# A change to a kernel

A Trainium2 kernel in raw Bass. Each change is traced through the code before it is run; then its result is given, and at the end why.

## The inputs

From the reference program:

~~~python
D_MODEL = 1024
BATCH = 1
SEQ = 256
DEPTH = 2
N_A_LAYERS = DEPTH // 2
N_B_LAYERS = DEPTH - N_A_LAYERS
PLE_DIM = 256
SSM_DIM = D_MODEL
SSM_GROUP_DIM = 16
SSM_GROUPS = SSM_DIM // SSM_GROUP_DIM
SSM_STATE = 64
SSM_CHUNK = 128
N_HEADS = 8
HEAD_DIM = 64
Q_BLOCK = 128
REL_BUCKETS = 32
REL_MAX_EXACT = REL_BUCKETS // 2
REL_MAX_DIST = 128
D_FF = 2816
CONV_WIDTH = 3
NEG_INF = -1e30
EPS = 1e-6
A_HEADS = 8
A_KV_HEADS = 2
A_WIDTH = A_HEADS * HEAD_DIM
A_KV_WIDTH = A_KV_HEADS * HEAD_DIM
IDX_HEADS = 4
IDX_DIM = 64
IDX_SCALE = (IDX_HEADS * IDX_DIM) ** -0.5
TOPK_MAX = 256
POOL_WINDOWS = (2, 4, 8, 16)
POOL_GROUP = 128
POOL_WIDTH = POOL_GROUP * len(POOL_WINDOWS)
EVEN_MIX_WIDTH = A_WIDTH + POOL_WIDTH
EVEN_IN_COLS = A_WIDTH + 2 * A_KV_WIDTH + IDX_HEADS * IDX_DIM + IDX_DIM + IDX_HEADS + POOL_WIDTH
C_HEADS = 16
C_WIDTH = C_HEADS * HEAD_DIM
D_FF_2 = -(-8 * D_MODEL // (3 * 256)) * 256
N_EVEN = (DEPTH + 1) // 2
N_ODD = DEPTH // 2
def setup_inputs(seed=0):
    out = dict(first_inputs(seed))
    for name, value in second_inputs(seed + 1).items():
        if name != "x":
            out[name + "_2"] = value
    return out
def setup_inputs(seed=0):
    import zlib
    import numpy as np
    out = dict(_drawn_inputs(seed))
    spreads = {}
    factors = {'ssm_norm': 3.835,
     'ssm_lambda_re': 8.0,
     'lambda_q1': 3.418,
     'lambda_k1': 4.62,
     'lambda_q2': 2.94,
     'lambda_k2': 4.326,
     'ple_norm': 3.691,
     'ev_q_norm_g_2': 8.0,
     'ev_k_norm_g_2': 8.0}
    for name, (base, spread) in spreads.items():
        noise = np.random.default_rng([zlib.crc32(name.encode()), seed]).standard_normal(out[name].shape)
        drawn = base * np.exp(spread * noise) if base else spread * noise
        out[name] = __import__('jax').numpy.asarray(drawn.astype(out[name].dtype))
    for name, factor in factors.items():
        out[name] = (out[name] * factor).astype(out[name].dtype)
    return out
~~~

## The kernel

This version passes the check below. Parts that the changes do not touch are left out, as marked.

~~~python
import math
from contextlib import ExitStack
import numpy as np
import concourse.bass as bass
from concourse import mybir
P = 128
D = 1024
T = 256
KT = D // P
TT = T // P
FF = 2816
STEPS = FF // (2 * P)
GROUPS, GDIM, STATE = 64, 16, 64
PAIRS = GROUPS // 2
HEADS, HD = 8, 64
SEL = 64
STICKS = 16
# ... lines 18 to 33 left out
UNITS = ["ssm", "s5", "ffn0", "ple0", "kv", "q", "diff", "ffn1", "ple1", "even", "mixed", "ffn2",
         "odd", "stick", "ffn3"]
UNIT = {n: i for i, n in enumerate(UNITS)}
SET = dict(ssm=2, s5=1, ffn0=0, ple0=0, kv=1, q=0, diff=1, ffn1=0, ple1=0, even=1, mixed=1,
# ... lines 38 to 50 left out
        self.sem, self.n, self.i, self.per = sem, 0, None, 0
# ... lines 52 to 58 left out
class Counts:
# ... lines 60 to 65 left out
    def up(self, ins, name):
        c = self.of(name)
        c.n += 1
        ins.then_inc(c.sem, 1)
    def up_and_wait(self, ins, name):
        self.up(ins, name)
        self.eng.wait_ge(self.of(name).sem, self.of(name).value())
    def tell(self, name):
        c = self.of(name)
        c.n += 1
        self.eng.sem_inc(c.sem, 1)
    def wait(self, name, k=1):
        c = self.of(name)
        c.n += k
        self.eng.wait_ge(c.sem, c.value())
# ... lines 81 to 87 left out
def program(nc, a, out):
# ... lines 89 to 91 left out
    with ctx:
        def sb(name, shape, dt=f32):
            return ctx.enter_context(nc.sbuf_tensor(name, shape, dt))
# ... lines 95 to 98 left out
        sq = sb("sq", [P, KT, T])
# ... lines 100 to 103 left out
        with nc.sbuf_tensor("mix_r", [P, MIX], f32r) as mix_r:
# ... lines 105 to 111 left out
        acc = ctx.enter_context(nc.psum_tensor("acc", [P, 4, 512], f32))
        up = [ctx.enter_context(nc.psum_tensor(f"up{i}", [P, 2, T], f32)) for i in range(2)]
        aux = [ctx.enter_context(nc.psum_tensor(f"aux{i}", [P, 512], f32)) for i in range(2)]
        eps, neg_lam, sub_g, lam_e = little[:, 0:1], little[:, 1:2], little[:, 2:3], little[:, 3:5]
# ... lines 116 to 122 left out
        def sem(name):
            if name not in sems:
                sems[name] = ctx.enter_context(nc.semaphore(name))
            return sems[name]
# ... lines 127 to 154 left out
        (d_k, d_q, d_v, d_bias, d_tmp, d_sq, d_l, d_a, d_at, d_st, d_half) = carve(
            (KT, T), (KT, T), (TT, D), (HEADS, T), (3, 2 * T), (2, 2 * T), (2, 2 * T), (2, T),
            (2, 2 * T), (64,), (P,))
        at = KT * T * 2 + TT * D + HEADS * T + 5 * 2 * T
        d_sq_r = mix_r[:, at:at + 4 * T].rearrange("p (a b) -> p a b", a=2)
        at += 2 * 2 * T + 2 * T + 2 * 2 * T + 64 + P
        d_half_r = mix_r[:, at:at + P]
        d_row = d_a.rearrange("p a b -> p (a b)")[0:HEADS, 0:384]
        d_oh = mix[0:33, 0:384 + HEADS]
        (e_v, e_k, e_q, e_pl, e_tmp, e_sq, e_l, e_a, e_at, e_mask, e_causal, e_w, e_rel, e_st, e_m8,
# ... lines 165 to 169 left out
        e_sq_r = mix_r[:, at:at + 4 * T].rearrange("p (a b) -> p a b", a=2)
        at += 2 * 2 * T
        e_half_r = mix_r[:, at:at + P]
        e_pb = e_tmp.rearrange("p a b -> p (a b)")[:, 0:4 * (16 + T)].rearrange("p (a b) -> p a b", a=4)
        (k_k, k_q, k_v, k_mask, k_tri, k_z, k_t, k_b, k_a, k_out) = carve(
# ... lines 175 to 182 left out
        def hi(name):
            return opnd[SET[name]][:, 0]
# ... lines 185 to 209 left out
        def _(pool):
# ... lines 211 to 226 left out
            for k, (f0, f1, op) in enumerate([(fr, fi, ALU.subtract), (fi, fr, ALU.add)]):
                c.up(nc.gpsimd.tensor_tensor(s_c[:, k], cr, f0, ALU.mult), "pool_step")
                c.up_and_wait(nc.gpsimd.tensor_tensor(s_cf, ci, f1, ALU.mult), "pool_step")
                c.up_and_wait(nc.gpsimd.tensor_tensor(s_c[:, k], s_c[:, k], s_cf, op), "s5_c_ready")
            def sums(n):
# ... lines 232 to 234 left out
                c.up(nc.gpsimd.tensor_tensor(m[:, :, 0], m[:, :, 0], r[:, :, 1], ALU.add), "s5_sum")
# ... lines 236 to 268 left out
            for g in range(4):
                wdt = 2 ** g
                c.up_and_wait(nc.gpsimd.tensor_tensor(dst[:, g:, 16:], src[:, g:, 16:], src[:, g:, 16 - wdt:16 + T - wdt],
                                                      ALU.add), "pool_step")
# ... lines 273 to 281 left out
        def _(act):
# ... lines 283 to 285 left out
            def high_part(s, i=None):
# ... lines 287 to 290 left out
                c.up(A(w_hi[:, s % SPLIT], ring[:, s % RING], ACT.Copy), "w_hi_ready")
# ... lines 292 to 295 left out
            def new_operand(name, squares=True):
                for m in range(KT):
                    if squares:
                        c.up(A(sq[:, m], x[:, m], ACT.Square), "sq_ready")
                    c.up(A(hi(name)[:, m], x[:, m], ACT.Copy, scale=gain(name, m)), "hi_ready")
            def from_psum(name, m, src, buf, scale=1.0):
# ... lines 302 to 304 left out
                c.up_and_wait(A(b, src, ACT.Copy, scale=scale), "act_step")
                c.up(A(hi(name)[:, m], b, ACT.Copy), "hi_ready")
            def rms(tokens=False):
                nc.scalar.preload_act_table_set("natural_log_exp_and_others")
                c.wait("ssq")
                c.up_and_wait(A(rstd[:], aux[1][:, 0:T], ACT.Ln, scale=1.0 / D, bias=eps), "act_step")
                c.up(A(rstd[:], rstd[:], ACT.Exp, scale=-0.5), "rstd")
                if tokens:
                    c.up_and_wait(A(tok[:, 2:4], aux[0][:, 0:2], ACT.Ln, scale=1.0 / D, bias=eps), "act_step")
                    c.up(A(tok[:, 2:4], tok[:, 2:4], ACT.Exp, scale=-0.5), "rstd_tok")
# ... lines 315 to 323 left out
            for m in range(KT):
                c.up(A(hi("ssm")[:, m], x[:, m], ACT.Copy, scale=gain("ssm", m)), "hi_ready")
            high_parts_to(1)
            for m in range(KT):
                c.up(A(sq[:, m], x[:, m], ACT.Square), "sq_ready")
# ... lines 329 to 334 left out
            c.up(A(w[:, 4], s_phi, ACT.Sin, scale=TWO_PI), "s5_sc")
            c.up(A(w[:, 5], s_phi, ACT.Sin, scale=TWO_PI / 2), "s5_sc")
            c.up(A(s_e[:, 2], w[:, 12], ACT.Sin, scale=TWO_PI), "s5_sc")
            c.up(A(w[:, 13], w[:, 12], ACT.Sin, scale=TWO_PI / 2), "s5_sc")
            def s5_tables(g):
                q = slice(8 * g, 8 * g + 8)
                c.wait("s5_frac")
                c.up_and_wait(A(s_cs[:, q], s_sn[:, q], ACT.Sin, scale=TWO_PI / 2), "s5_sin")
                c.up(A(s_sn[:, q], s_sn[:, q], ACT.Sin, scale=TWO_PI), "s5_sin")
# ... lines 344 to 349 left out
            def u_high(m):
                act.wait_ge(sem("up_free"), m // 2 + 1)
                c.up(A(hi("s5")[:, m], sq[:, m], ACT.Copy), "u_hi")
# ... lines 353 to 358 left out
            c.up(A(b_hi, s_b, ACT.Copy), "b_hi")
# ... lines 360 to 363 left out
            for m in range(KT):
# ... lines 365 to 368 left out
                c.up_and_wait(A(s_y[:, 1], s_y[:, 0], ACT.Gelu_apprx_tanh), "act_step")
                c.up(A(hi("s5")[:, m], s_y[:, 1], ACT.Copy), "hi_ready")
            def operand_tile(name, m):
                c.wait("x_ready")
                c.up(A(sq[:, m], x[:, m], ACT.Square), "sq_ready")
                c.up(A(hi(name)[:, m], x[:, m], ACT.Copy, scale=gain(name, m)), "hi_ready")
# ... lines 375 to 412 left out
            def pe_operand(l):
                act.wait_ge(dma[f"pe{l}"], 16)
                for k in range(2):
                    c.up(A(opnd[1][:, 0, 6 + k], f_pe[:, k], ACT.Copy), "pe_hi")
# ... lines 417 to 433 left out
            def head_norms(n, count, raw, sqb, sq_r, first, banks):
                if n < count:
                    if n >= 2:
                        act.wait_ge(sem("qk_ready"), first + n - 1)
                    c.wait("hn_raw")
                    c.up_and_wait(A(sqb[:, n % 2], raw[:, n % 3], ACT.Square), "act_step")
                    if n:
                        act.wait_ge(sem("hn_ssq"), first + n)
                    c.up(A(sq_r[:, 0], sqb[:, n % 2], ACT.Copy), "hn_sq")
                if 1 <= n <= count:
                    b = sqb[:, (n - 1) % 2]
# ... lines 445 to 447 left out
                    c.up_and_wait(A(b, banks[(n - 1) % 2], ACT.Ln, scale=1.0 / HD, bias=eps), "hn_ln")
                    c.up(A(b, b, ACT.Exp, scale=-0.5), "hn_rstd")
            def softmax_exp(n, lbuf, st):
                nk = P * (n % 2 + 1)
                c.wait("neg_max")
                b = n % 2
                for e in range(2):
                    L = lbuf[:, b].rearrange("p (c k) -> p c k", c=2)[:, e, 0:nk]
                    c.up(A(L, L, ACT.Exp, bias=st[:, 40 + 2 * b + e:41 + 2 * b + e],
                           accum_out=st[:, 44 + 2 * b + e:45 + 2 * b + e]), "exps")
            def attn_copy(n, at, per):
                nk = n % 2 + 1
                c.wait("at_ps")
                src = up[n % 2][:].rearrange("p a t -> p (a t)").rearrange("p (j k q) -> p j k q", j=per, k=4 // per)
                for j in range(per):
                    t = (n // 2) % 2
                    dst = at[:, per * t + j].rearrange("p (k q) -> p k q", k=2)[:, 0:nk, (n % 2) * P:(n % 2) * P + P]
                    c.up(A(dst, src[:, j, 0:nk], ACT.Copy), "at_sb")
            act.dma_start(f_pe[:, 0:2], a["p0"]).then_inc(dma["pe0"], 16)
            pe_operand(0)
            ffn(0, "ple0")
            ple(0, ["kv", "q"])
            S = START["kvq"]
            high_parts_to(S + 2)
            c.wait("mix_free")
            act.dma_start(d_oh, a["bias_oh"]).then_inc(dma["bias_oh"], 16)
            act.dma_start(d_half, a["halves"]).then_inc(dma["halves"], 16)
            rms(True)
            high_parts_to(S + 3)
            c.wait("bias_sb")
            act.dma_start(a["scratch"], d_row.unsqueeze(1).broadcast_to([HEADS, P, 384])).then_inc(dma["bias_w"], 16)
            act.wait_ge(dma["halves"], 16)
            c.up(A(d_half_r, d_half, ACT.Copy), "half_r")
            for n in range(8 + 1):
                high_parts_to(S + 4 + n + 2)
                if n == 4:
                    act.wait_ge(dma["bias_w"], 16)
# ... lines 485 to 508 stand in the diff
            ffn(1, "ple1")
            ple(1, ["even"])
            S = START["evin"]
            high_parts_to(S + 2)
            c.wait("mix_free")
            act.dma_start(e_half, a["halves"]).then_inc(dma["halves"], 16)
            act.dma_start(e_causal, a["causal"]).then_inc(dma["causal"], 16)
# ... lines 516 to 533 stand in the diff
                    from_psum("mixed", h, aux[h % 2][:, 0:T], e_out)
            for m in range(4):
                c.wait("pool_ps")
                from_psum("mixed", 4 + m, acc[:, m, 0:T], e_out, pcol("pscale", m, 1))
            residual("ffn2", START["evout"])
            ffn(2, "odd")
            S = START["qkv"]
            high_parts_to(S + 2)
            c.wait("mix_free")
            act.dma_start(k_mask, a["stickmask"]).then_inc(dma["stickmask"], 16)
            act.dma_start(k_tri, a["tri"]).then_inc(dma["stickmask"], 16)
            rms(True)
            for s in range(S, S + 12):
                high_parts_to(s + 2)
            high_parts_to(S + 14)
# ... lines 549 to 557 stand in the diff
                    h = n - 3
                    c.wait("log_a")
                    if h >= 2:
                        c.wait("stick_pv")
                    c.up(A(k_a[:, h % 2], k_z[:, h % 4], ACT.Exp), "a_sb")
                if n >= 6 and n % 2 == 0:
                    m = n // 2 - 3
                    act.wait_ge(sem("stick_pv"), 2 * m + 2)
                    from_psum("stick", m, aux[m % 2][:, 0:T], k_out)
            residual("ffn3", START["out"])
            ffn(3, None)
        @block.vector
        def _(dve):
            c = Counts(dve, sem)
            V = nc.vector
            def step(ins):
                c.up_and_wait(ins, "dve_step")
            def low_tile(name, m, squares=True):
                c.wait("hi_ready")
                c.up(V.scalar_tensor_tensor(lo(name)[:, m], x[:, m], gain(name, m), hi(name)[:, m].bitcast(f32),
                                            ALU.mult, ALU.subtract), "lo_ready")
                if squares:
                    add_square(m)
            def low_of(name, m, buf):
                c.wait("hi_ready")
                c.up(V.tensor_tensor(lo(name)[:, m], buf[:, m % 2], hi(name)[:, m].bitcast(f32), ALU.subtract),
                     "lo_ready")
            def add_square(m):
# ... lines 586 to 588 left out
                if m:
                    c.up(V.tensor_tensor(sq[:, 0], sq[:, 0], sq[:, m], ALU.add), "sq_sum")
            def over_rms(dst, u):
                c.up_and_wait(V.tensor_tensor(dst, up[u][:], rstd[:].unsqueeze(1).broadcast_to([P, 2, T]), ALU.mult),
# ... lines 593 to 596 left out
            def less_whole_turns(dst, src, tmp):
                step(V.tensor_scalar(tmp, src, ROUND, -ROUND, ALU.add, ALU.add))
                step(V.tensor_tensor(dst, src, tmp, ALU.subtract))
            dve.wait_ge(dma["s5_par"], 16)
            c.wait("dt")
            c.up_and_wait(V.tensor_tensor(w[:, 1], lr, w[:, 0], ALU.mult), "s5_mu")
# ... lines 603 to 607 left out
            c.tell("s5_turn")
            dve.wait_ge(dma["par"], 16)
            step(V.tensor_tensor(tok[:, 0:2], pcol("lam")[:, 0:2], pcol("lam")[:, 2:4], ALU.mult))
            c.up(V.tensor_scalar(sub_g, pcol("subln"), 1.0 - LAM_INIT, None, ALU.mult), "lam_prod")
            def s5_turns(g):
# ... lines 613 to 616 left out
                c.tell("s5_frac")
            def s5_cosines(g):
                q = slice(8 * g, 8 * g + 8)
                c.wait("s5_half")
                step(V.tensor_scalar(s_cs[:, q], s_cs[:, q], -2.0, 1.0, ALU.mult, ALU.add))
                c.tell("s5_tables")
            def s5_u_low(g):
                c.wait("u_hi", 2)
                q = slice(2 * g, 2 * g + 2)
                c.up(V.tensor_tensor(lo("s5")[:, q], sq[:, q], hi("s5")[:, q].bitcast(f32), ALU.subtract), "u_lo")
# ... lines 627 to 634 left out
            for h in (4, 2, 1):
                c.up_and_wait(V.tensor_tensor(sq[:, 0:h], sq[:, 0:h], sq[:, h:2 * h], ALU.add), "sq_sum")
# ... lines 637 to 639 left out
            step(V.tensor_scalar(neg_lam, neg_lam, -LAM_INIT, None, ALU.add))
            for s in range(4):
                if s == 0:
# ... lines 643 to 645 left out
                    step(V.tensor_scalar(w[:, 6], w[:, 6], -2.0, 1.0, ALU.mult, ALU.add))
                    step(V.tensor_tensor(w[:, 6], w[:, 6], s_mag, ALU.mult))
                    step(V.tensor_scalar(w[:, 6], w[:, 6], -1.0, None, ALU.add))
# ... lines 649 to 651 left out
                    step(V.tensor_tensor(w[:, 8], w[:, 8], w[:, 9], ALU.add))
# ... lines 653 to 655 left out
                    step(V.tensor_tensor(w[:, 9], w[:, 9], w[:, 10], ALU.add))
# ... lines 657 to 662 left out
                    step(V.tensor_scalar(s_e[:, 0], w[:, 13], -2.0, 1.0, ALU.mult, ALU.add))
                    step(V.tensor_scalar(s_e[:, 1], s_e[:, 2], -1.0, None, ALU.mult))
                    c.tell("s5_f")
# ... lines 666 to 670 left out
                over_rms(sq[:, 2 * s:2 * s + 2], s % 2)
# ... lines 672 to 680 left out
            def s5_products(n):
# ... lines 682 to 686 left out
                bu = acc[:, 2 * (n % 2):2 * (n % 2) + 2].rearrange("p e (k t) -> p e k t", t=P)
                c.up(V.tensor_tensor(by_chunk(s_m[:, n % 3]), local(s_cs, n, 4), bu, ALU.mult), "s5_prod")
                c.up(V.tensor_tensor(by_chunk(s_m[:, 3]), local(s_sn, n, 4), bu, ALU.mult), "s5_prod")
            def s5_scans(n):
                z = s_m[:, n % 3]
                def scans(chunk):
                    q = slice(chunk * P, chunk * P + P)
                    for e in range(2):
                        r = s_mag[:, 2 * n + e:2 * n + e + 1].broadcast_to([P, P])
                        for k in range(2):
                            ins = V.tensor_tensor_scan(z[:, e, k, q], r, z[:, e, k, q],
                                                       s_init[:, e, k:k + 1] if chunk else 0.0, ALU.mult, ALU.add)
# ... lines 699 to 705 left out
                c.up(V.tensor_tensor(s_init[:, :, 0], s_t[:, 0, :, 0], s_t[:, 1, :, 1], ALU.add), "dve_step")
                step(V.tensor_tensor(s_init[:, :, 1], s_t[:, 0, :, 1], s_t[:, 1, :, 0], ALU.add))
                scans(1)
                c.tell("s5_scan")
# ... lines 710 to 716 left out
            def s5_output(m):
                dve.wait_ge(sem("s5_y"), 2 * m + 2)
                c.up_and_wait(V.scalar_tensor_tensor(s_y[:, 0], sq[:, m], pcol("dskip", m, 1), aux[m % 2][:, 0:T],
                                                     ALU.mult, ALU.add), "s5_ysum")
            def s5_low(m):
                c.wait("hi_ready")
                c.up(V.tensor_tensor(lo("s5")[:, m], s_y[:, 1], hi("s5")[:, m].bitcast(f32), ALU.subtract), "lo_ready")
# ... lines 724 to 746 left out
            for m in range(KT):
                c.wait("gated")
                step(V.tensor_tensor(f_h[:, 0], up[m % 2][:, 0], f_gg[:, 0], ALU.mult))
                c.tell("up_free")
                c.up_and_wait(V.tensor_tensor(x[:, m], x[:, m], f_h[:, 0], ALU.add), "x_ready")
# ... lines 752 to 754 left out
            def ffn(l, end):
# ... lines 756 to 761 left out
                def tile(s, k, u, i, n, parity, part):
                    dve.wait_ge(sem("mm_done"), s + k + 1 if i is None else i * 6 + (s + k + 1))
                    us = f_u[:, 0:2, 2:258]
                    if conv:
                        over_rms(us, u)
                        for t in range(2):
# ... lines 768 to 774 left out
                            step(V.tensor_scalar(f_c[:, t], f_u[:, t, 2:258], w4[2], w4[3], ALU.mult, ALU.add))
                            step(V.scalar_tensor_tensor(f_c[:, t], f_u[:, t, 1:257], w4[1], f_c[:, t], ALU.mult, ALU.add))
                            ins = V.scalar_tensor_tensor(f_c[:, t], f_u[:, t, 0:256], w4[0], f_c[:, t], ALU.mult, ALU.add)
                            if t == 0:
                                c.up_and_wait(ins, "g_ready")
# ... lines 780 to 782 left out
                    else:
                        over_rms(us, u)
                        c.tell("g_ready")
# ... lines 786 to 790 left out
                    c.up_and_wait(V.tensor_tensor(hl, f_h[:, 0], hh.bitcast(f32), ALU.subtract), "h_ready")
# ... lines 792 to 803 left out
                for m in range(KT):
                    if m % 2 == 0:
                        c.wait("acc_bank") if m < KT - 2 else dve.wait_ge(sem("mm_done"), S + 33)
                    c.up_and_wait(V.tensor_tensor(x[:, m], x[:, m], acc[:, m // 2, (m % 2) * T:(m % 2) * T + T],
                                                  ALU.add), "x_ready")
# ... lines 809 to 817 left out
            def ple(l, ends):
                S = START[f"ple{l}"]
                u0 = BANK[f"ple{l}"]
                c.wait("rstd")
                for g in range(4):
                    b = 2 * (g % 2)
                    dve.wait_ge(sem("mm_done"), S + g + 2)
                    over_rms(f_u[:, b:b + 2, 2:258], (u0 + g) % 2)
                    c.tell("ple_u")
                    c.wait("gated")
                    step(V.tensor_tensor(f_c[:, b:b + 2], f_c[:, b:b + 2],
                                         acc[:, g].rearrange("p (a t) -> p a t", a=2), ALU.mult))
                    for e in range(2):
                        m = 2 * g + e
                        c.up_and_wait(V.tensor_tensor(x[:, m], x[:, m], f_c[:, b + e], ALU.add), "x_ready")
                        if m:
                            low_tile(ends[0], m - 1)
                low_tile(ends[0], KT - 1)
                c.tell("mix_free")
                for name in ends[1:]:
                    for m in range(KT):
                        low_tile(name, m, squares=False)
            def residual(name, S, u0):
                for g in range(4):
                    dve.wait_ge(sem("mm_done"), S + g + 1)
                    for e in range(2):
                        m = 2 * g + e
                        c.up_and_wait(V.tensor_tensor(x[:, m], x[:, m], up[(u0 + g) % 2][:, e], ALU.add), "x_ready")
                        if m:
                            low_tile(name, m - 1)
                    c.tell("up_free")
                low_tile(name, KT - 1)
            def values(s, u, dst, n):
# ... lines 851 to 862 stand in the diff
                nk = P * (n % 2 + 1)
                b = n % 2
                L = lbuf[:, b].rearrange("p (c k) -> p c k", c=2)[:, :, 0:nk]
                c.wait("scores")
                S2 = acc[:, 2 * b:2 * b + 2, 0:nk]
                c.up_and_wait(V.scalar_tensor_tensor(L, S2, HD ** -0.5, bias.unsqueeze(1).broadcast_to([P, 2, nk]),
                                                     ALU.mult, ALU.add), "scores_read")
                c.up(V.tensor_reduce(st[:, 40 + 2 * b:42 + 2 * b], L, AX.X, ALU.max, negate=True), "neg_max")
            def softmax_tail(n, lbuf, abuf, st, diff):
                nk = P * (n % 2 + 1)
                b = n % 2
                L = lbuf[:, b].rearrange("p (c k) -> p c k", c=2)[:, :, 0:nk]
                c.wait("exps", 2)
                if n >= 2:
                    c.wait("at_ps")
                r = st[:, 48 + 2 * b:50 + 2 * b]
                step(V.reciprocal(r, st[:, 44 + 2 * b:46 + 2 * b]))
                if diff:
                    step(V.tensor_tensor(r[:, 1:2], r[:, 1:2], neg_lam, ALU.mult))
                    step(V.tensor_scalar(L[:, 1], L[:, 1], r[:, 1:2], None, ALU.mult))
                    c.up(V.scalar_tensor_tensor(abuf[:, b, 0:nk], L[:, 0], r[:, 0:1], L[:, 1], ALU.mult, ALU.add),
                         "probs")
                else:
                    ab = abuf[:, b].rearrange("p (c k) -> p c k", c=2)
                    step(V.tensor_scalar(ab[:, 0, 0:nk], L[:, 0], r[:, 0:1], None, ALU.mult))
                    c.up(V.tensor_scalar(ab[:, 1, 0:nk], L[:, 1], r[:, 1:2], None, ALU.mult), "probs")
                dve.wait_ge(sem("probs"), c.of("probs").value())
            pe_operand()
            ffn(0, "ple0")
            ple(0, ["kv", "q"])
            S, u0 = START["kvq"], BANK["kvq"]
            c.wait("rstd_tok")
            for g in range(4):
                values(S + g, (u0 + g) % 2, d_v[:, :, g * 256:(g + 1) * 256], 256)
                c.tell("up_free")
                if g == 1:
                    c.wait("bias_ps")
                    c.up(V.tensor_copy(d_row, aux[0][0:HEADS, 0:384]), "bias_sb")
            c.wait("rstd")
            def diff_normed(n):
                c.wait("hn_rstd")
                dst = (d_k if n % 2 == 0 else d_q)[:, 2 * (n // 2):2 * (n // 2) + 2]
                c.up_and_wait(V.scalar_tensor_tensor(dst, d_tmp[:, n % 3].rearrange("p (a t) -> p a t", a=2),
                                                     pcol("qk", n % 2, 1),
                                                     d_sq[:, n % 2].rearrange("p (a t) -> p a t", a=2),
# ... lines 908 to 931 stand in the diff
                                                ALU.mult, ALU.subtract), "lo_ready")
            c.wait("at_ps", 2)
            residual("ffn1", START["wo"], BANK["wo"])
            pe_operand()
            ffn(1, "ple1")
            ple(1, ["even"])
            S, u0 = START["evin"], BANK["evin"]
            c.wait("rstd_tok")
            dve.wait_ge(sem("mm_done"), S + 1)
            for t in range(TT):
                step(V.tensor_scalar(e_v[:, t], up[u0 % 2][:, t, 0:P], tok[:, 2 + t:3 + t], None, ALU.mult))
                step(V.tensor_scalar(e_w[:, t], up[u0 % 2][:, t, P:P + 4], tok[:, 2 + t:3 + t], 1.0 / 16,
                                     ALU.mult, ALU.mult))
            c.tell("up_free")
            c.wait("rstd")
            def even_normed(n):
                c.wait("hn_rstd")
                src = e_tmp[:, n % 3].rearrange("p (a t) -> p a t", a=2)
                bc = e_sq[:, n % 2].rearrange("p (a t) -> p a t", a=2)
                if n == 0:
                    c.up_and_wait(V.scalar_tensor_tensor(e_k, src[:, 0], pcol("evqk", 0, 1), bc[:, 0],
                                                         ALU.mult, ALU.mult), "qk_ready")
                else:
                    c.up_and_wait(V.scalar_tensor_tensor(e_q[:, 2 * n - 2:2 * n], src, pcol("evqk", 1, 1), bc,
                                                         ALU.mult, ALU.mult), "qk_ready")
            def pooled_slot(g):
# ... lines 958 to 973 stand in the diff
                    step(V.max(e_m8, sc))
                    step(V.match_replace(sc, e_m8, sc, TAKEN))
                    if r in between:
                        between[r]()
# ... lines 978 to 994 stand in the diff
            for n in range(8 + 4):
                if n < 8:
                    softmax_head(n, e_l, e_st, e_mask[:, n % 2, 0:P * (n % 2 + 1)])
                if 1 <= n <= 8:
                    softmax_tail(n - 1, e_l, e_a, e_st, False)
                if n >= 7 and n % 2:
                    low_of("mixed", (n - 7) // 2, e_out)
            for m in range(3, KT):
                low_of("mixed", m, e_out)
            residual("ffn2", START["evout"], BANK["evout"])
            ffn(2, "odd")
            c.tell("mix_free")
            S, u0 = START["qkv"], BANK["qkv"]
            c.wait("rstd_tok")
            for g in range(4):
                values(S + g, (u0 + g) % 2, k_v[:, :, g * 256:(g + 1) * 256], 256)
                c.tell("up_free")
            c.wait("rstd")
            for n in range(8):
                dve.wait_ge(sem("mm_done"), S + 5 + n)
                dst = (k_k if n % 2 == 0 else k_q)[:, 2 * (n // 2):2 * (n // 2) + 2]
                over_rms(dst, (u0 + 4 + n) % 2)
                c.tell("stick_qk")
            dve.wait_ge(dma["stickmask"], 32)
            for n in range(STICKS + 3):
                if n < STICKS:
                    c.wait("z_ps")
                    if n >= 4:
                        c.wait("a_sb")
                    c.up(V.scalar_tensor_tensor(k_z[:, n % 4], acc[:, n % 2, 0:384], HD ** -0.5, k_mask,
                                                ALU.mult, ALU.add), "z_sb")
                if n >= 3:
                    h = n - 3
# ... lines 1028 to 1037 stand in the diff
                    low_of("stick", (n - 7) // 2, k_out)
            low_of("stick", 6, k_out)
            low_of("stick", 7, k_out)
            residual("ffn3", START["out"], BANK["out"])
            ffn(3, None)
        @block.tensor
        def _(pe):
            c = Counts(pe, sem)
            MM = nc.tensor.matmul
            used = [0]
            def slot_ready(s, i=None):
                pe.wait_ge(sem("w_ready"), s + 1 if i is None else i * 6 + (s + 1))
            def bank(i=None, loop_uses=0):
                u = used[0]
                used[0] += 1
                if u >= 2:
                    pe.wait_ge(sem("up_free"), u - 1 if i is None else i * 4 + (u - 1))
                return up[u % 2]
            def three(o, l_hi, l_lo, r_hi, r_lo, start, stop):
                MM(o, l_hi, r_hi, start=start, stop=False, skip_group_check=True)
                MM(o, l_lo, r_hi, start=False, stop=False, skip_group_check=True)
                return MM(o, l_hi, r_lo, start=False, stop=stop, skip_group_check=True)
            def up_slot(name, s, i=None, fresh=False, tiles=2):
# ... lines 1061 to 1063 left out
                for k in range(KT):
                    if fresh:
                        c.wait("hi_ready")
                        c.wait("lo_ready")
                    for m in range(tiles):
                        w = slice((2 * k + m) * P, (2 * k + m + 1) * P)
                        ins = three(o[:, m], w_hi[:, b, w], w_lo[:, b, w], hi(name)[:, k], lo(name)[:, k],
                                    k == 0 and m == 0, k == KT - 1)
                c.up(ins, "mm_done")
            def token_slot(name, s, fresh=False):
# ... lines 1074 to 1076 left out
                for k in range(KT):
                    if fresh:
                        c.wait("hi_ready")
                        c.wait("lo_ready")
                    for t in range(TT):
                        w = slice(2 * k * P, (2 * k + 2) * P)
                        q = slice(t * P, (t + 1) * P)
                        ins = three(o[:, t], hi(name)[:, k, q], lo(name)[:, k, q], w_hi[:, b, w], w_lo[:, b, w],
                                    k == 0 and t == 0, k == KT - 1)
                c.up(ins, "mm_done")
            def down_slot(s, ops, first, last, i=None, each=False, added=None):
                slot_ready(s, i)
                b = s % SPLIT
                for m in range(KT):
                    if added is not None and m % 2 == 0:
                        pe.wait_ge(sem("x_ready"), added + m + 2)
                    for k in range(2):
                        w = slice((8 * k + m) * P, (8 * k + m + 1) * P)
                        ins = three(acc[:, m // 2, (m % 2) * T:(m % 2) * T + T], w_hi[:, b, w], w_lo[:, b, w],
# ... lines 1096 to 1100 left out
            def rms(tokens=False, adds=KT - 1):
                c.wait("sq_sum", adds)
                ins = MM(aux[1][:, 0:T], ones, sq[:, 0], start=True, stop=True)
                if tokens:
                    for t in range(TT):
                        ins = MM(aux[0][:, t:t + 1], sq[:, 0, t * P:(t + 1) * P], ones[:, 0:1], start=True, stop=True)
# ... lines 1107 to 1118 left out
            def s5_in(n):
# ... lines 1120 to 1124 left out
                for e in range(2):
                    r = slice(32 * (2 * b + e), 32 * (2 * b + e) + 32)
                    for k in range(2):
                        ins = three(acc[:, 2 * b + e, k * T:(k + 1) * T], b_hi[r, k, m], b_lo[r, k, m],
                                    hi("s5")[r, m], lo("s5")[r, m], True, True)
# ... lines 1130 to 1194 left out
            def head_stats(n, sq_r, half_r, banks):
# ... lines 1196 to 1199 left out
                MM(banks[n % 2], half_r, sq_r[:, 0], start=True, stop=False, skip_group_check=True)
                c.up(MM(banks[n % 2], half_r, sq_r[:, 1], start=False, stop=True, skip_group_check=True), "hn_ssq")
            def transposes(n, abuf, per):
                nk = n % 2 + 1
# ... lines 1204 to 1206 left out
                for j in range(per):
                    for k in range(nk):
# ... lines 1209 to 1224 left out
            c.up(MM(aux[0][0:HEADS, 0:384], d_oh[:, 384:384 + HEADS], d_oh[:, 0:384], start=True, stop=True), "bias_ps")
            token_slot("kv", S + 2)
            token_slot("kv", S + 3)
            c.wait("hi_ready", 8)
            c.wait("lo_ready", 8)
            c.wait("half_r")
            for n in range(8 + 1):
                if n < 8:
                    up_slot("kv" if n % 2 == 0 else "q", S + 4 + n)
                if n >= 1:
                    head_stats(n - 1, d_sq_r, d_half_r, [acc[:, 0], acc[:, 1]])
            c.wait("hn_ln", 2)
            c.wait("qk_ready", 8)
            def diff_scores(n):
                h, qb = n // 2, n % 2
                if n >= 2:
                    c.wait("scores_read")
                for e in range(2):
                    r = slice(HD * e, HD * e + HD)
                    ins = MM(acc[:, 2 * (n % 2) + e, 0:P * (qb + 1)], d_q[r, h, qb * P:(qb + 1) * P],
                             d_k[r, h, 0:P * (qb + 1)], start=True, stop=True)
                c.up(ins, "scores")
            def diff_values(h):
                pe.wait_ge(sem("at_sb"), 2 * h + 2)
                if h >= 2:
# ... lines 1250 to 1266 stand in the diff
            assert used[0] == BANK["wo"]
            for g in range(4):
                up_slot("diff", S + g, fresh=(g == 0))
            ffn(1, "ffn1")
            ple(1)
            S = START["evin"]
            assert used[0] == BANK["evin"]
            token_slot("even", S, fresh=True)
            rms(True)
            banks = [aux[0][:], aux[1][:]]
            up_slot("even", S + 1)
            up_slot("even", S + 2)
# ... lines 1279 to 1285 stand in the diff
                             e_pl[r, 1 + h // 2, qb * P:(qb + 1) * P], e_pl[r, 0, 0:P * (qb + 1)],
                             start=True, stop=True)
                c.up(ins, "idx_ps")
            index_scores(0)
            up_slot("even", S + 3)
            index_scores(1)
            up_slot("even", S + 4)
            head_stats(1, e_sq_r, e_half_r, banks)
            up_slot("even", S + 5)
# ... lines 1295 to 1303 stand in the diff
                if n >= 2:
                    c.wait("scores_read")
                for e in range(2):
                    r = slice(HD * e, HD * e + HD)
                    ins = MM(acc[:, 2 * (n % 2) + e, 0:P * (qb + 1)], e_q[r, h, qb * P:(qb + 1) * P],
                             e_k[r, 0:P * (qb + 1)], start=True, stop=True)
                c.up(ins, "scores")
            at0 = 2 * HEADS
            for n in range(8 + 4):
                if n < 8:
                    even_scores(n)
                if 3 <= n < 11:
                    transposes(n - 3, e_a, 2)
                if n >= 5 and n % 2:
                    h = (n - 5) // 2
                    pe.wait_ge(sem("at_sb"), at0 + 4 * (h + 1))
                    if h >= 2:
                        pe.wait_ge(sem("hi_ready"), KT * UNIT["mixed"] + h - 1)
                    for e in range(2):
                        o = aux[h % 2][HD * e:HD * e + HD]
                        at = e_at[:, 2 * (h % 2) + e]
# ... lines 1325 to 1329 left out
                if n == 9:
                    c.wait("scores_read", 2)
                    c.wait("pooled")
                    for m in range(4):
                        c.up(MM(acc[:, m, 0:T], e_pw[:, m], e_cnt[:, m], start=True, stop=True), "pool_ps")
# ... lines 1335 to 1351 left out
            for n in range(STICKS + 4):
                if n < STICKS:
                    m, r = n // 2, slice(HD * (n % 2), HD * (n % 2) + HD)
                    if n >= 2:
                        c.wait("z_sb")
                    MM(acc[:, n % 2, 0:T], k_k[r, m, 0:P], k_q[r, m, 0:T], start=True, stop=True)
                    c.up(MM(acc[:, n % 2, T:T + P], k_k[r, m, P:T], k_q[r, m, P:T], start=True, stop=True), "z_ps")
                if 2 <= n < STICKS + 2:
# ... lines 1360 to 1363 left out
                    o, b = acc[:, 2 + h % 2], k_b[:, h % 2]
# ... lines 1365 to 1368 left out
                if n >= 4:
# ... lines 1370 to 1372 left out
                    if h % 2 == 0 and m >= 2:
                        pe.wait_ge(sem("hi_ready"), KT * UNIT["stick"] + m - 1)
# ... lines 1375 to 1443 left out
def _layout(i):
# ... lines 1445 to 1476 left out
    wb = np.concatenate([i["rel_bias"], np.full((1, HEADS), NEG, f)])
# ... lines 1478 to 1488 left out
def kernel(**inputs):
# ... lines 1490 to 1495 left out
    scratch = nc.dram_tensor("bias_rows", (HEADS * P * 384,), f32, kind="Internal").ap()
    a["scratch"] = scratch.rearrange("(h p m) -> h p m", h=HEADS, p=P)
    a["scratch_toeplitz"] = bass.AP(tensor=scratch.tensor, offset=P - 1, ap=[[383, P], [P * 384, HEADS], [1, T]])
# ... lines 1499 to 1502 left out
~~~

## The check

Each version is built for the chip and then run in the instruction-level simulator with its race detector on. The run must end, and the outputs must be finite and agree with the reference within bounds. A version can fail by a data race, a semaphore race, a deadlock, NaN or inf, wrong values, a read of memory that it has not written, or a refusal by the build. The simulator fills memory that was never written with NaN and refuses most reads of bytes that still belong to an earlier tile.

## Change 1, to the kernel above

~~~diff
--- before.py
+++ after.py
@@ -485,24 +485,26 @@
                     act.dma_start(d_bias, a["scratch_toeplitz"]).then_inc(dma["bias_r"], 16)
                 head_norms(n, 8, d_tmp, d_sq, d_sq_r, 0, [acc[:, 0], acc[:, 1]])
             high_parts_to(S + 14)
-            for n in range(2 * HEADS + 9):
-                if n < 2 * HEADS:
-                    softmax_exp(n, d_l, d_st)
-                if 3 <= n < 2 * HEADS + 3:
-                    attn_copy(n - 3, d_at, 1)
-                if n % 2 and 5 <= n < 2 * HEADS + 5:
-                    h = (n - 5) // 2
+            for n in range(2 * HEADS + 10):
+                if n % 2 and 7 <= n < 2 * HEADS + 7:
+                    h = (n - 7) // 2
                     c.wait("pv")
                     c.up(A(sq[:, h], aux[h % 2][:, 0:T], ACT.Copy), "o_raw")
                     c.up(A(d_q[:, h], aux[h % 2][:, 0:T], ACT.Square), "o_sq")
-                if n % 2 == 0 and 8 <= n < 2 * HEADS + 8:
-                    h = n // 2 - 4
+                if n % 2 and 9 <= n < 2 * HEADS + 9:
+                    h = (n - 9) // 2
                     c.wait("o_ssq")
                     c.up_and_wait(A(d_q[:, h], aux[h % 2][:, T:2 * T], ACT.Ln, scale=1.0 / P, bias=eps), "o_ln")
                     c.up(A(d_q[:, h], d_q[:, h], ACT.Exp, scale=-0.5), "o_rstd")
-                if n % 2 == 0 and n >= 10:
+                if n % 2 and n >= 11:
                     c.wait("o_norm")
-                    c.up(A(hi("diff")[:, n // 2 - 5], sq[:, n // 2 - 5], ACT.Copy, scale=sub_g), "hi_ready")
+                    c.up(A(hi("diff")[:, (n - 11) // 2], sq[:, (n - 11) // 2], ACT.Copy, scale=sub_g), "hi_ready")
+                if 3 <= n < 2 * HEADS + 3:
+                    attn_copy(n - 3, d_at, 1)
+                if n < 2 * HEADS:
+                    softmax_exp(n, d_l, d_st)
+            c.wait("o_norm")
+            c.up(A(hi("diff")[:, HEADS - 1], sq[:, HEADS - 1], ACT.Copy, scale=sub_g), "hi_ready")
             residual("ffn1", START["wo"])
             act.dma_start(f_pe[:, 0:2], a["p1"]).then_inc(dma["pe1"], 16)
             pe_operand(1)
@@ -516,18 +518,23 @@
             act.dma_start(e_cnt, a["count"]).then_inc(dma["causal"], 16)
             act.dma_start(e_pw, a["pool_w"]).then_inc(dma["causal"], 16)
             rms(True)
+            e_relu = e_at.rearrange("p a b -> p (a b)").rearrange("p (q h k) -> p q h k", q=2, h=4)
             for n in range(3 + 1):
                 high_parts_to(S + (3, 5, 6, 8)[n])
+                if n in (1, 2):
+                    nk = P * n
+                    c.wait("idx_ps")
+                    c.up(A(e_relu[:, n - 1, :, 0:nk], acc[:, 0:4, 0:nk], ACT.Relu), "idx_relu")
                 if n == 0:
                     act.wait_ge(dma["halves"], 32)
                     c.up(A(e_half_r, e_half, ACT.Copy), "half_r")
                 head_norms(n, 3, e_tmp, e_sq, e_sq_r, 8, [aux[0][:], aux[1][:]])
             high_parts_to(S + 9)
             for n in range(8 + 5):
+                if 3 <= n < 11:
+                    attn_copy(n - 3, e_at, 2)
                 if n < 8:
                     softmax_exp(n, e_l, e_st)
-                if 3 <= n < 11:
-                    attn_copy(n - 3, e_at, 2)
                 if n >= 6 and n % 2 == 0:
                     c.wait("pv")
                     h = n // 2 - 3
@@ -549,9 +556,8 @@
             nc.scalar.preload_act_table_set("natural_log_exp_and_others")
             for n in range(STICKS + 5):
                 if n < STICKS:
-                    c.wait("z_sb")
+                    c.wait("z_abs")
                     t = k_t[:, n % 2]
-                    c.up_and_wait(A(t, k_z[:, n % 4], ACT.Abs), "act_step")
                     c.up_and_wait(A(t, t, ACT.Exp, scale=-1.0), "act_step")
                     c.up(A(t, t, ACT.Ln, bias=1.0), "log1p")
                 if 3 <= n < STICKS + 3:
@@ -851,12 +857,11 @@
                 dve.wait_ge(sem("mm_done"), s + 1)
                 for t in range(TT):
                     step(V.tensor_scalar(dst[:, t], up[u][:, t, 0:n], tok[:, 2 + t:3 + t], None, ALU.mult))
-            def head_raw(n, s, u, tmp, sqb, sq_r, normed=None):
+            def head_raw(n, s, u, tmp):
                 dve.wait_ge(sem("mm_done"), s + 1)
                 over_rms(tmp[:, n % 3].rearrange("p (a t) -> p a t", a=2), u)
                 c.tell("hn_raw")
-                if normed and n >= 2:
-                    normed(n - 2)
+            def head_low(n, sqb, sq_r):
                 c.wait("hn_sq")
                 c.up(V.tensor_tensor(sq_r[:, 1], sqb[:, n % 2], sq_r[:, 0].bitcast(f32), ALU.subtract), "hn_lo")
             def softmax_head(n, lbuf, st, bias):
@@ -908,24 +913,26 @@
                                                      ALU.mult, ALU.mult), "qk_ready")
             for n in range(8 + 2):
                 if n < 8:
-                    head_raw(n, S + 4 + n, (u0 + 4 + n) % 2, d_tmp, d_sq, d_sq_r, diff_normed)
-                else:
+                    head_raw(n, S + 4 + n, (u0 + 4 + n) % 2, d_tmp)
+                if n >= 2:
                     diff_normed(n - 2)
+                if n < 8:
+                    head_low(n, d_sq, d_sq_r)
             dve.wait_ge(dma["bias_r"], 16)
-            for n in range(2 * HEADS + 9):
+            for n in range(2 * HEADS + 10):
                 if n < 2 * HEADS:
                     h = n // 2
                     bias = d_bias[:, h, 0:T] if n % 2 else d_bias[:, h, P:T]
                     softmax_head(n, d_l, d_st, bias)
                 if 1 <= n <= 2 * HEADS:
                     softmax_tail(n - 1, d_l, d_a, d_st, True)
-                if n % 2 and n >= 9:
-                    h = (n - 9) // 2
+                if n % 2 == 0 and 10 <= n < 2 * HEADS + 10:
+                    h = (n - 10) // 2
                     c.wait("o_raw")
                     c.wait("o_rstd")
                     c.up(V.tensor_tensor(sq[:, h], sq[:, h], d_q[:, h], ALU.mult), "o_norm")
-                if n % 2 == 0 and n >= 10:
-                    h = n // 2 - 5
+                if n % 2 and n >= 11:
+                    h = (n - 11) // 2
                     dve.wait_ge(sem("o_norm"), h + 1)
                     c.wait("hi_ready")
                     c.up(V.scalar_tensor_tensor(lo("diff")[:, h], sq[:, h], sub_g, hi("diff")[:, h].bitcast(f32),
@@ -958,16 +965,14 @@
                 dve.wait_ge(sem("mm_done"), S + 6 + g)
                 over_rms(e_u[:, 2 * g:2 * g + 2, 16:], (u0 + 5 + g) % 2)
                 c.tell("pool_in")
+            e_relu = e_at.rearrange("p a b -> p (a b)").rearrange("p (q h k) -> p q h k", q=2, h=4)
             def index(qb, between):
                 nk = P * (qb + 1)
                 sc = e_mask[:, qb, 0:nk]
-                c.wait("idx_ps")
-                step(V.tensor_copy(sc, e_causal[:, qb, 0:nk]))
+                c.wait("idx_relu")
                 for h in range(4):
-                    rel = acc[:, h, 0:nk]
-                    step(V.tensor_scalar(e_rel[:, 0:nk], rel, 0.0, e_w[:, qb, h:h + 1], ALU.max, ALU.mult))
-                    step(V.tensor_tensor(sc, sc, e_rel[:, 0:nk], ALU.add))
-                c.tell("idx_read")
+                    step(V.scalar_tensor_tensor(sc, e_relu[:, qb, h, 0:nk], e_w[:, qb, h:h + 1],
+                                                sc if h else e_causal[:, qb, 0:nk], ALU.mult, ALU.add))
                 if -1 in between:
                     between[-1]()
                 for r in range(SEL // 8):
@@ -978,17 +983,21 @@
                 step(V.tensor_scalar(sc, sc, TAKEN / 2, NEG, ALU.is_gt, ALU.mult))
                 step(V.tensor_tensor(sc, sc, e_causal[:, qb, 0:nk], ALU.add))
             def raw(n, s):
-                head_raw(n, S + s, (u0 + s) % 2, e_tmp, e_sq, e_sq_r)
+                head_raw(n, S + s, (u0 + s) % 2, e_tmp)
+            def low(n):
+                head_low(n, e_sq, e_sq_r)
             raw(0, 1)
             step(V.tensor_copy(e_pl[:, 0], e_tmp[:, 0, T:2 * T]))
+            low(0)
             for b in (e_u, e_pa):
                 step(V.memset(b[:, :, 0:16], 0.0))
             dve.wait_ge(sem("mm_done"), S + 3)
             over_rms(e_pl[:, 1:3], (u0 + 2) % 2)
             c.tell("idx_ready")
             dve.wait_ge(dma["causal"], 48)
-            index(0, {3: lambda: raw(1, 3), 6: lambda: even_normed(0)})
-            index(1, {-1: lambda: raw(2, 4), 2: lambda: even_normed(1), 5: lambda: pooled_slot(0)})
+            index(0, {4: lambda: raw(1, 3), 7: lambda: low(1)})
+            even_normed(0)
+            index(1, {-1: lambda: raw(2, 4), 1: lambda: low(2), 3: lambda: even_normed(1), 5: lambda: pooled_slot(0)})
             even_normed(2)
             step(V.memset(e_pb[:, :, 0:16], 0.0))
             pooled_slot(1)
@@ -1028,10 +1037,13 @@
                     c.wait("remain")
                     c.up(V.tensor_tensor(k_z[:, h % 4], k_z[:, h % 4], acc[:, 2 + h % 2, 0:384], ALU.subtract),
                          "log_a")
+                if n < STICKS:
+                    dve.wait_ge(sem("z_sb"), n + 1)
+                    c.up(V.scalar_tensor_tensor(k_t[:, n % 2], k_z[:, n % 4], -1.0, k_z[:, n % 4], ALU.mult, ALU.max),
+                         "z_abs")
                 if 1 <= n <= STICKS:
                     c.wait("log1p")
                     h = n - 1
-                    dve.wait_ge(sem("z_sb"), n)
                     c.up(V.scalar_tensor_tensor(k_b[:, h % 2], k_z[:, h % 4], 0.0, k_t[:, h % 2], ALU.max, ALU.add),
                          "brk")
                 if n >= 7 and n % 2:
@@ -1250,17 +1262,17 @@
                     pe.wait_ge(sem("o_ln"), h - 1)
                 ins = head_values(h, aux[h % 2], d_v[:, :, h * P:(h + 1) * P], d_at[:, h % 2], P)
                 c.up(ins, "pv")
-            for n in range(2 * HEADS + 6):
+            for n in range(2 * HEADS + 7):
                 if n < 2 * HEADS:
                     diff_scores(n)
                 if 3 <= n < 2 * HEADS + 3:
                     transposes(n - 3, d_a, 1)
-                if n % 2 and n >= 7:
-                    h = (n - 7) // 2
+                if n % 2 == 0 and n >= 8:
+                    h = n // 2 - 4
                     c.wait("o_sq")
                     c.up(MM(aux[h % 2][:, T:2 * T], ones, d_q[:, h], start=True, stop=True), "o_ssq")
-                if n % 2 and 5 <= n < 2 * HEADS + 5:
-                    diff_values((n - 5) // 2)
+                if n % 2 == 0 and 6 <= n < 2 * HEADS + 6:
+                    diff_values(n // 2 - 3)
             c.wait("scores_read", 2)
             c.wait("at_sb", 2)
             S = START["wo"]
@@ -1279,7 +1291,7 @@
             c.wait("half_r")
             head_stats(0, e_sq_r, e_half_r, banks)
             def index_scores(qb):
-                c.wait("idx_read" if qb else "idx_ready")
+                c.wait("idx_relu" if qb else "idx_ready")
                 for h in range(4):
                     r = slice(HD * (h % 2), HD * (h % 2) + HD)
                     ins = MM(acc[:, h, 0:P * (qb + 1)],
@@ -1295,9 +1307,8 @@
             up_slot("even", S + 6)
             head_stats(2, e_sq_r, e_half_r, banks)
             c.wait("hn_ln", 2)
-            c.wait("qk_ready")
-            c.wait("qk_ready", 2)
-            c.wait("idx_read")
+            c.wait("idx_relu")
+            c.wait("qk_ready", 3)
             pe.wait_ge(sem("up_free"), BANK["evout"])
             def even_scores(n):
                 h, qb = n // 2, n % 2
~~~

### Trace

1. Hunks in order.
 - ACT diff loop: range goes from `2 * HEADS + 9` to `2 * HEADS + 10`; the `pv`, `o_ssq` and `o_norm` stages move to odd n and ahead of `attn_copy` and `softmax_exp`; a tail `c.wait("o_norm")` plus a `hi_ready` increment follows the loop.
 - ACT even part: a Relu of `acc` into `e_relu` (a view of `e_at`) with `idx_relu`; `attn_copy` moves before `softmax_exp`.
 - ACT stick: Abs is removed, and `z_abs` replaces `z_sb`.
 - DVE: `head_raw` is split into `head_raw` and `head_low`.
 - DVE diff loop: range 26, `o_norm` on even n, low part on odd n.
 - DVE `index`: reads `e_relu`; `idx_read` is gone; `raw` and `low` callbacks are re-placed.
 - DVE stick: `z_abs` is produced into `k_t`.
 - PE: diff loop range 23 with even slots; `idx_read` becomes `idx_relu`; `qk_ready` waits are merged.

2. PE diff loop, n = 0..22. `if n % 2 == 0 and 6 <= n < 2 * HEADS + 6` gives n = 6, 8, ..., 20, so `diff_values(0..7)`. `if n % 2 == 0 and n >= 8` gives n = 8, ..., 22, so `o_ssq` for h = 0..7. Eight `pv` and eight `o_ssq` increments.

3. ACT against PE, early trips. PE n=6 runs `diff_values(0)`, needing `at_sb` 2, from `attn_copy(0)` and `attn_copy(1)` at ACT n=3 and 4. ACT n=7 waits `pv` 1 and posts `o_raw` and `o_sq`. PE n=8 waits `o_sq` 1 and posts `o_ssq`. ACT n=9 takes it and posts `o_ln` and `o_rstd`. PE n=10 runs `diff_values(2)`, whose `pe.wait_ge(sem("o_ln"), h - 1)` needs 1, met at ACT n=9. Does moving the PV stage ahead of `softmax_exp` make a cycle? ACT n=9 needs only PE n=8, whose `diff_scores(8)` needs the read of scores 6, made at DVE n=6. DVE n=6 also runs tail 5, which needs exps 5 from ACT n=5. Every dependence points to an earlier trip, so the start of the loop runs.

4. Is `d_at` overwritten while PE reads it? `attn_copy(4)` at ACT n=7 writes half t = (4//2)%2 = 0, which `diff_values(0)` read. The `c.wait("pv")` for h=0 now sits earlier in that same trip. In general `attn_copy(2h)` runs at n=2h+3, where pv h-2 has just been awaited. Ordered.

5. Do banks `aux[0]` and `aux[1]` collide? `o_ssq` h writes `aux[h % 2]` after `o_sq` h, which follows both ACT reads of that bank; the Trainium skill's page on PSUM calls ScalarE's queue strict FIFO. The next write to that bank, `diff_values(h+2)`, waits for `o_ln` h, whose Ln is the last read there. Closed for all eight heads.

6. DVE diff loop, n = 0..25. `if n % 2 == 0 and 10 <= n < 2 * HEADS + 10` gives n = 10, 12, ..., 24: h = 0..7, eight increments of `o_norm`. The odd branch runs n = 11, ..., 25: h = 0..7. It uses `dve.wait_ge(sem("o_norm"), h + 1)`, at most 8.

7. ACT consumption of `o_norm`. The loop is `for n in range(2 * HEADS + 10)`, so n = 0..25. `if n % 2 and n >= 11` holds for n = 11, 13, 15, 17, 19, 21, 23, 25: eight trips, h = (n-11)//2 = 0..7. At n=25 the index is 7, which is `HEADS - 1`. Each trip does `c.wait("o_norm")`, so that counter stands at 8 after the loop.

8. Then the code after the loop: `c.wait("o_norm")` and `c.up(A(hi("diff")[:, HEADS - 1], ...), "hi_ready")`. Is this the last head, left out of the loop? Step 7 shows head 7 was already done at n=25, so this is a second pass for it. `wait` does `c.n += k` and `wait_ge(c.sem, c.value())`, so the awaited count is 9 on a semaphore that step 6 raises 8 times. The old loop, range 25 with even n from 10 to 24, also waited 8 times and had no tail; the passing version balances.

9. Can another increment supply the ninth? The printed producer of `o_norm` is the single DVE line, run once in a straight-line stage. DVE, after n=25, goes to `c.wait("at_ps", 2)` and `residual("ffn1", ...)`, which waits for `mm_done` of the output projection. PE's projection, `up_slot("diff", S + g, fresh=(g == 0))`, needs hi and lo tiles 0..7, which it has, so it can start; DVE adds into `x` and its `low_tile` waits for the `hi_ready` that ACT's `residual("ffn1", START["wo"])` would post. ACT is still parked at `o_norm` 9. DVE therefore waits on ACT, and none of the code it would reach raises `o_norm`. (Were ACT released, the extra `hi_ready` would also shift every later count by one.)

10. Remaining places, briefly. Diff norms: `head_raw`, then `diff_normed(n - 2)`, then `head_low` keeps the former order for n < 8, and for n = 8, 9 only the norm runs. Closed.

11. Index part. `e_relu` is 2×4×256 = 2048 words; `e_at` is indexed up to `2 * (h % 2) + e` = 3, four blocks of 512, if its left-out shape matches `d_at`'s row width. `acc` qb 0 is read by Relu at ACT n=1, and `index_scores(1)` waits `idx_relu` 1. `low(1)` waits `hn_sq`, posted at ACT n=1 once `hn_raw` 1 has come from callback 4, which precedes callback 7. `even_normed(0)` follows, giving `qk_ready` 9 for ACT n=2. `raw(2)` at -1 precedes `even_normed(1)` at 3. No cycle. PE's three `qk_ready` waits equal the former 1 + 2.

12. Stick. `k_t[:, n % 2]` is rewritten at DVE trip n; its last reader, `brk` of n-2, ran on DVE in trip n-1 after `log1p` n-2. It is a same-engine read-then-write without an intermediate wait, in stream order. `z_sb` n+1 is waited before `k_z` is read for `z_abs`. ACT gets `z_abs` before its Exp. No missing producer.

13. Weighing. The stages before the end of the diff loop are ordered in the places checked. The ninth `o_norm` wait on ACT has only eight increments on every schedule, and DVE then stalls behind ACT. The forecast is a hang at the end of the differential attention, before `ffn1`.

Verdict before the run: it deadlocks (chance of passing: 3 in 100).

### Result

The version deadlocked.

~~~text
DeadlockException: Deadlock detected!
simulate(): machine quiescent with 47 timeline(s) still parked — deadlock:
  core 0 I-1093: parked on SemWait { wait: SyncWait { sync_type: semaphore, id: 183, ant_name: Some("o_norm"), wait_mode: sem_ge_imm, wait_value: Some(9), wait_reg: None }, receive_overhead_ns: 8 }
  core 0 I-13063: parked on SemWait { wait: SyncWait { sync_type: semaphore, id: 121, ant_name: Some("w_ready"), wait_mode: sem_ge_reg, wait_value: None, wait_reg: Some("SP_tmp_70") }, receive_overhead_ns: 0 }
  core 0 I-335: parked on SemWait { wait: SyncWait { sync_type: semaphore, id: 123, ant_name: Some("w_hi_ready"), wait_mode: sem_ge_reg, wait_value: None, wait_reg: Some("Pool_tmp_332") }, receive_overhead_ns: 35 }
  core 0 I-3752: parked on SemWait { wait: SyncWait { sync_type: semaphore, id: 139, ant_name: Some("hi_ready"), wait_mode: sem_ge_imm, wait_value: Some(57), wait_reg: None }, receive_overhead_ns: 7 }
[cut]
~~~

## Trying a fix

Steps 7 to 9 of the trace already found this fault. I-1093, parked on `o_norm` at 9, is their tail wait; I-3752, parked on `hi_ready` at 57, wants the first "ffn1" tile, behind it. A repair must leave eight waits and eight diff tiles; dropping the tail keeps the new stages.

~~~diff
--- before.py
+++ after.py
@@ -504,6 +504,4 @@
                 if n < 2 * HEADS:
                     softmax_exp(n, d_l, d_st)
-            c.wait("o_norm")
-            c.up(A(hi("diff")[:, HEADS - 1], sq[:, HEADS - 1], ACT.Copy, scale=sub_g), "hi_ready")
             residual("ffn1", START["wo"])
             act.dma_start(f_pe[:, 0:2], a["p1"]).then_inc(dma["pe1"], 16)
~~~

With the tail gone, ACT waits for `o_norm` eight times against eight increments, the last at n=25, and `hi_ready` leaves the stage at 8 * UNIT["ffn1"] = 56, so the next tile is 57 as awaited. The index and stick hunks, which the run had not completed, balance on paper: two `idx_relu`, three `qk_ready`, sixteen `z_abs`. The remaining risk is a race there, in the reuse of `e_at` or `k_t`, or in left-out lines. Chance of passing: 88 in 100.

The patched version passed the check.

The run confirms the cure in the simulator, a chip not having been run: the tail was the only surplus, and the check reported no second fault behind it. The patch gives up no stage and no overlap of the change. Shortening the scalar loop to `range(2 * HEADS + 9)` and keeping the tail would serve as well. The index and stick hunks passed with the rest; no run tested them alone.

## Why change 1 failed

The deciding rule comes from the code: eight increments cannot meet a wait for nine. Before the change the scalar stage had no tail, so its trips alone matched the vector stage's increments.

A chip would hang as well; the Trainium skill's page on debugging hangs lists unsatisfiable semaphore waits as a cause. A chip was not run.

The trace in hindsight. The forecast was right. Step 8 decided it, on the eight trips counted in step 7 and the eight increments in step 6. Step 9's account of the vector stalling behind the scalar engine fits the parked wait of I-3752, for the first "ffn1" tile.

Step 12 is false in "without an intermediate wait": `dve.wait_ge(sem("z_sb"), n + 1)` stands directly before the `z_abs` write, between it and the earlier `brk` read. The closing there still holds.

Step 3 is false in "Every dependence points to an earlier trip" and in "needs only PE n=8": in trip n the scalar engine's `attn_copy(n - 3, d_at, 1)` needs the PE's `transposes(n - 3, d_a, 1)` of the same trip, and its `softmax_exp(n, d_l, d_st)` waits for the `neg_max` that the vector engine posts in the same trip. These same-trip waits close no cycle, and the run reached the end of the loop, so the step's conclusion holds. Step 1 is also loose: the `pv` stage already stood on odd n; its start moves from n = 5 to n = 7, and it moves ahead of `attn_copy` and `softmax_exp`.

Step 11's capacity for `e_relu` rested on the left-out shape of `e_at`. The first run, parked before "ffn1", does not settle steps 11 and 12; the patched version keeps those lines and passed, which settles them for the simulator only.

To carry over. When a software-pipelined loop is re-staggered and a tail is added after it, list the trips on which each stage fires and compare total waits with total increments: a tail is needed only for a trip that the loop's range leaves out.
